# A change to a kernel

A Trainium2 kernel in Tile. Each change is traced through the code before it is run; then its result is given, and at the end why.

## The inputs

From the reference program:

~~~python
D_MODEL = 1024
BATCH = 1
SEQ = 1024
DEPTH = 1
CHUNK = 64
Q_BLOCK = 128
HEAD_DIM = 64
N_RET_HEADS = 8
N_FOX_HEADS = 8
RET_WIDTH = N_RET_HEADS * HEAD_DIM
FOX_WIDTH = N_FOX_HEADS * HEAD_DIM
MIX_WIDTH = RET_WIDTH + FOX_WIDTH
N_MEM = 256
N_XATTN_HEADS = 4
XATTN_HEAD_DIM = D_MODEL // N_XATTN_HEADS
D_FF = -(-8 * D_MODEL // (3 * 256)) * 256
ROPE_BASE = 10000.0
EPS = 1e-6
NEG_INF = -1e30
IN_SIZES = (RET_WIDTH, RET_WIDTH, RET_WIDTH, RET_WIDTH, FOX_WIDTH, FOX_WIDTH, FOX_WIDTH, N_FOX_HEADS)
IN_WIDTH = sum(IN_SIZES)
kernel_name = "hymba_retention_fox_hybrid_block"
_drawn_inputs = setup_inputs
def setup_inputs(seed: int = 0) -> dict:
    key = jax.random.key(seed)
    ks = jax.random.split(key, 24)
    f32 = jnp.float32
    D = D_MODEL
    def w(k, shape, fan_in):
        return jax.random.normal(k, shape, f32) * fan_in ** -0.5
    def gain(k, shape):
        return 1.0 + 0.02 * jax.random.normal(k, shape, f32)
    return {
        "x": jax.random.normal(ks[0], (BATCH, SEQ, D), f32),
        "mem": jax.random.normal(ks[1], (BATCH, N_MEM, D), f32),
        "g_mix": gain(ks[2], (DEPTH, D)),
        "w_in": w(ks[3], (DEPTH, D, IN_WIDTH), D),
        "b_forget": jax.random.uniform(ks[4], (DEPTH, N_FOX_HEADS), f32, 1.0, 4.0),
        "g_ret_out": gain(ks[5], (DEPTH, N_RET_HEADS, HEAD_DIM)),
        "g_fox_q": gain(ks[6], (DEPTH, HEAD_DIM)),
        "g_fox_k": gain(ks[7], (DEPTH, HEAD_DIM)),
        "w_out": w(ks[8], (DEPTH, MIX_WIDTH, D), MIX_WIDTH),
        "g_xattn": gain(ks[9], (DEPTH, D)),
        "w_xq": w(ks[10], (DEPTH, D, D), D),
        "w_xkv": w(ks[11], (DEPTH, D, 2 * D), D),
        "g_mem": gain(ks[12], (DEPTH, D)),
        "g_xq": gain(ks[13], (DEPTH, XATTN_HEAD_DIM)),
        "g_xk": gain(ks[14], (DEPTH, XATTN_HEAD_DIM)),
        "w_xo": w(ks[15], (DEPTH, D, D), D),
        "g_ffn": gain(ks[16], (DEPTH, D)),
        "w_gate": w(ks[17], (DEPTH, D, D_FF), D),
        "w_up": w(ks[18], (DEPTH, D, D_FF), D),
        "w_down": w(ks[19], (DEPTH, D_FF, D), D_FF),
    }
def setup_inputs(seed=0):
    import zlib
    import numpy as np
    out = dict(_drawn_inputs(seed))
    spreads = {}
    factors = {'g_mix': 2.878,
     'g_ret_out': 6.616,
     'g_fox_q': 8.0,
     'g_fox_k': 8.0,
     'g_xattn': 8.0,
     'g_mem': 8.0,
     'g_xq': 8.0,
     'g_xk': 8.0,
     'g_ffn': 11.866}
    for name, (base, spread) in spreads.items():
        noise = np.random.default_rng([zlib.crc32(name.encode()), seed]).standard_normal(out[name].shape)
        drawn = base * np.exp(spread * noise) if base else spread * noise
        out[name] = __import__('jax').numpy.asarray(drawn.astype(out[name].dtype))
    for name, factor in factors.items():
        out[name] = (out[name] * factor).astype(out[name].dtype)
    return out
~~~

## The kernel

This version passes the check below. Parts that the changes do not touch are left out, as marked.

~~~python
import math
from contextlib import ExitStack
import numpy as np
import concourse.bacc as bacc
import concourse.bass as bass
import concourse.tile as tile
from concourse import mybir
from concourse.bass_utils import run_bass_kernel_spmd
F32 = mybir.dt.float32
F32R = mybir.dt.float32r
AF = mybir.ActivationFunctionType
ALU = mybir.AluOpType
AX = mybir.AxisListType
PSUM = bass.MemoryType.PSUM
DRAM = bass.MemoryType.DRAM
P = 128
D = 1024
T = 1024
NT = T // P
KC = D // P
HD = 64
NP_ = 4
RW = 512
M = 256
NX = 4
XD = 256
FF = 2816
NF_ = FF // P
# ... lines 29 to 58 left out
NS = 3
NTP = 2
# ... lines 61 to 74 left out
P_TP = 200
# ... lines 76 to 81 left out
class Driver:
# ... lines 83 to 87 left out
    def spawn(self, gen, delay=0.0):
        self.threads.append([self.now + delay, None, gen])
# ... lines 90 to 101 left out
    def _ready(self, th):
        return th[0] <= self.now and (th[1] is None or th[1]())
    def run(self, main):
        line = [self.now, None, main]
        while line is not None or self.threads:
            th = next((t for t in self.threads if self._ready(t)), None)
            if th is not None:
                if not self._step(th):
                    self.threads.remove(th)
            elif line is not None and self._ready(line):
                if not self._step(line):
                    line = None
            else:
                self.now += 100.0
                if self.now > 5e6:
                    raise AssertionError("the chains wait for each other")
    def take(self, tag, n, hold):
        sl = self.slots.setdefault(tag, [0.0] * n)
        yield lambda: min(sl) <= self.now
        sl[sl.index(min(sl))] = self.now + hold * HOLD
def trace(tc, a, out):
    nc = tc.nc
    ctx = ExitStack()
    drv = Driver()
    def pool(name, bufs=1, side="left", space=None, stack=None):
        kw = dict(name=name, bufs=bufs)
        if space is not None:
            kw["space"] = space
        else:
            kw["side"] = side
        if space != DRAM:
            kw["reuse_waits"] = "tile"
        cm = tc.tile_pool(**kw)
        return (stack or ctx).enter_context(cm)
    mm, act, dve, pol, sp = nc.tensor, nc.scalar, nc.vector, nc.gpsimd, nc.sync
    prio = lambda n: tc.high_priority(offset=n)
    f32 = lambda t: t.bitcast(F32)
    TR = 109.0
    flip = lambda o, x: mm.transpose(o, x, ident)
    act.preload_act_table_set("natural_log_exp_and_others")
    NG = NT // 2
    dram = pool("scratch", space=DRAM)
# ... lines 144 to 149 stand in the diff
    sm = pool("small", 2)
    ps = pool("ps", 1, space=PSUM)
    ps_mm = lambda: ps.tile([P, 512], F32, name="ps_mm", tag="mm", bufs=2)
    ps_s = lambda: ps.tile([P, 512], F32, name="ps_s", tag="s", bufs=NS)
    ps_tp = lambda: ps.tile([P, 4, P], F32, name="ps_tp", tag="tp", bufs=NTP)
# ... lines 155 to 167 stand in the diff
        cvn[0] += 1
        return [bt(i + n, shape, name) for n, name in enumerate(names)]
    wcount = [-1]
    def split_w(raw, shape):
        n = wcount[0] % 8 if wcount[0] >= 0 else 7
        if n < 3:
            hi, lo = (bt(W_AT[n] + i, shape, name) for i, name in enumerate(("w_hi", "w_lo")))
        else:
            hi = wA.tile(shape, F32R, name="w_hi", tag="whi")
            lo = wA.tile(shape, F32R, name="w_lo", tag="wlo")
        if wcount[0] >= 0:
            wcount[0] += 1
        with prio(P_W):
            act.copy(hi, raw)
            dve.tensor_tensor(lo, raw, f32(hi), ALU.subtract)
        return hi, lo
    def fetch_rows(src, k2, width, segs):
        raw = raws.tile([P, 2, 520 if width > 512 else 512], F32, name="raw", tag="raw")
        v = src[k2 * 2 * P:(k2 + 1) * 2 * P, :].rearrange("(k p) c -> p k c", p=P)
        off = 0
        for c0, m, pitch, n in segs:
            if m == 1:
                sp.dma_start(raw[:, :, off:off + n], v[:, :, c0:c0 + n])
            else:
                s0 = c0 % pitch
                for k in range(2):
                    pieces = v[:, k, c0 - s0:c0 - s0 + m * pitch].rearrange("p (s c) -> p s c", s=m)[:, :, s0:s0 + n]
                    sp.dma_start(raw[:, k, off:off + m * n].rearrange("p (s c) -> p s c", s=m), pieces)
            off += m * n
        return raw[:, :, :width]
    def load_rows(src, k2, width, segs):
        return split_w(fetch_rows(src, k2, width, segs), [P, 2, width])
    def load_cols(src, c):
        return [load_rows(src[:, c * 512:(c + 1) * 512], k2, 512, [(0, 1, 0, 512)]) for k2 in range(KC // 2)]
    def load_full(src):
        return [load_cols(src, c) for c in range(2)]
    def prod3(o, xh, xl, wh, wl, first, last):
        mm.matmul(o, xh, wh, start=first, stop=False)
        mm.matmul(o, xh, wl, start=False, stop=False)
        mm.matmul(o, xl, wh, start=False, stop=last)
    def gemm(o, x, w, c0, c1):
        xh, xl = x
        for k in range(KC):
            wh, wl = w[k // 2]
            prod3(o, xh[:, k, :], xl[:, k, :], wh[:, k % 2, c0:c1], wl[:, k % 2, c0:c1], k == 0, k == KC - 1)
            yield 3 * (max(c1 - c0, 256) / 2.4 + 2.5), 0.0
    def rstd(ss, n, inv):
# ... lines 215 to 218 left out
        dve.tensor_scalar(ms, ss, inv, EPS, ALU.mult, ALU.add)
        act.activation(t, ms, AF.Ln)
        act.activation(y, t, AF.Exp, scale=-0.5)
        dve.tensor_tensor(t, ms, y, ALU.mult)
        dve.scalar_tensor_tensor(t, t, -0.5, y, ALU.mult, ALU.mult)
        dve.scalar_tensor_tensor(r, t, 1.5, y, ALU.add, ALU.mult)
        return r
    def transpose_split(src, n, hi, lo):
        for b in range(0, n, 4):
            yield from take_tp(1800)
            tp = ps_tp()
            for j in range(4):
                flip(tp[:, j, :], src[:, (b + j) * P:(b + j + 1) * P])
            with prio(P_TP):
                act.copy(hi[:, b:b + 4, :], tp)
                dve.tensor_tensor(lo[:, b:b + 4, :], tp, f32(hi[:, b:b + 4, :]), ALU.subtract)
            yield 4 * TR, 0.0
    def norm(xt, gbc, xs):
        ss = sm.tile([P, 1], F32, name="ss", tag="ss1")
        act.activation(xs, xt, AF.Square, accum_out=ss)
        r = rstd(ss, 1, 1.0 / D)
        dve.scalar_tensor_tensor(xs, xt, r, gbc, ALU.mult, ALU.mult)
    def bcast(dst, src):
        sp.dma_start(dst, src.unsqueeze(0).to_broadcast([P, D]))
# ... lines 243 to 246 left out
    def chunk_segs(c):
        kind, p = order[c]
        first, n = (0, 4) if kind == "r" else (4, 3)
        segs = [(first * RW + p * P, n, RW, P)]
        if c == 0:
            segs.append((7 * RW, 1, 0, 8))
        width = n * P + (8 if c == 0 else 0)
        return width, segs
    def load_chunk(c):
        if c < len(order):
            weights[c] = [load_rows(a["w_in"], k2, *chunk_segs(c)) for k2 in range(KC // 2)]
    FX = ExitStack()
    foxp = pool("fox", 1, side="right", stack=FX)
    RT = ExitStack()
    retp = pool("ret", 1, side="right", stack=RT)
    xts, hnT = {}, {}
    def x_load(t):
        xts[t] = foxp.tile([P, T], F32, name="xt", tag="s_sb", bufs=4)
        sp.dma_start(xts[t], a["x"][t * P:(t + 1) * P, :])
    def x_scale(t):
        xs = foxp.tile([P, 2, T], F32, name="xs", tag=("kst", "vst")[t % 2], bufs=1)[:, 0, :]
        norm(xts.pop(t), gmix, xs)
        return xs
    def x_parts(t, xs):
# ... lines 271 to 277 stand in the diff
    gg = foxp.tile([P, 2, T], F32, name="gg", tag="fb", bufs=1)
    gmix, grow = gg[:, 0, :], gg[0:1, 1, :]
    sp.dma_start(grow, a["g_mix"].unsqueeze(0))
    sp.dma_start(tri, a["c_tri"])
    ones = tri[0:1, :]
    x_load(0)
    sp.dma_start(ident, a["c_ident"])
    x_load(1)
    first_raw = [fetch_rows(a["w_in"], k2, *chunk_segs(0)) for k2 in range(3)]
    x_load(2)
    dmask = retp.tile([P, 8, P], F32, name="dmask")
    gqt = retp.tile([P, NP_, P], F32, name="gqt")
    kdec = retp.tile([P, 8], F32, name="kdec")
    cdec = retp.tile([P, NP_], F32, name="cdec")
    cs = retp.tile([P, NT, 2, HD // 2], F32, name="cs")
# ... lines 293 to 296 left out
    ff = retp.tile([P, NT, 8], F32, name="ff")
    def load_tables():
        sp.dma_start(cs, a["c_cs"])
        sp.dma_start(gqt, a["c_gq"])
        sp.dma_start(dmask, a["c_dmask"])
        sp.dma_start(kdec, a["c_kdec"])
        sp.dma_start(cdec, a["c_cdec"])
        sp.dma_start(gret, a["g_ret_out"].rearrange("(c h) d -> (h d) c", h=2))
        for half in range(2):
            sp.dma_start(gqk[half * HD:(half + 1) * HD, 0:1], a["g_fox_q"].unsqueeze(1))
            sp.dma_start(gqk[half * HD:(half + 1) * HD, 1:2], a["g_fox_k"].unsqueeze(1))
        dve.tensor_scalar(gqk[:, 0:1], gqk[:, 0:1], -(HD ** -0.5), None, ALU.mult)
        sp.dma_start(bf, a["b_forget"].unsqueeze(0).to_broadcast([P, 8]))
# ... lines 310 to 314 left out
    def ret_gate(p, g, ro, rg):
        n, nh = RG, 2 * RG
        r3 = lambda x: x.rearrange("p t (h d) -> p (t h) d", d=HD)
        fl = lambda x: x.rearrange("p t c -> p (t c)")
        with prio(P_GATE):
            mu = sm.tile([P, nh], F32, name="mu", tag="mu")
            vs = sm.tile([P, nh], F32, name="vs", tag="vs")
            dve.tensor_reduce(mu, r3(ro), AX.X, ALU.add)
            dve.tensor_scalar(mu, mu, 1.0 / HD, None, ALU.mult)
            pol.tensor_tensor(r3(ro), r3(ro), mu.unsqueeze(2).to_broadcast([P, nh, HD]), ALU.subtract)
            sq = retp.tile([P, n, P], F32, name="sq", tag="sq", bufs=1)
            act.activation(fl(sq), fl(ro), AF.Square)
            dve.tensor_reduce(vs, r3(sq), AX.X, ALU.add)
            r = rstd(vs, nh, 1.0 / HD)
            act.activation(fl(sq), fl(rg), AF.Exp, scale=-1.0)
            act.activation(fl(sq), fl(sq), AF.Ln, bias=1.0)
            act.activation(fl(sq), fl(sq), AF.Exp, scale=-1.0)
# ... lines 332 to 336 left out
        tp = ps_tp()
# ... lines 338 to 345 left out
    def ret_tile(p, t, v, rot, ro, prev):
        yield lambda: prev[0] == t
        yield from take_tp(1200)
        tp = ps_tp()
# ... lines 350 to 352 left out
        kT = retp.tile([P, P], F32, name="kT", tag="kT", bufs=2)
# ... lines 354 to 370 left out
        if t < NT - 1:
            yield from take_s(1100)
            kv = ps_s()
# ... lines 374 to 393 left out
    def start(w):
# ... lines 395 to 398 left out
        shape = [P, 2, first_raw[0].shape[2]]
# ... lines 400 to 406 left out
        xs = x_scale(2)
        w.append(split_w(first_raw[3], shape))
        os = [[ps_mm(), ps_mm()], [ps_s(), ps_s()]]
        for k in range(KC):
            wh, wl = w[k // 2]
            for t in range(2):
                xh, xl = hnT[t]
                for n, o in enumerate(os[t]):
                    cols = slice(n * 260, (n + 1) * 260)
# ... lines 416 to 419 left out
    def x_next(t):
        if t + 1 < NT:
            x_load(t + 1)
        xs = x_scale(t)
# ... lines 424 to 512 left out
    def fox_group(p, g, h, qa, qb, kst, vst, fb):
# ... lines 514 to 557 left out
        def transposes(jb):
            yield from take_tp(1500)
            tp = ps_tp()
# ... lines 561 to 572 left out
        def products():
            jb, ph, pl, nu, at = blocks.pop(0)
            yield lambda: drv.now >= at
            for j, u0, cols in ((jb, 0, slice(0, 256)), (jb + 1, 2, slice(0, 256) if nu == 4 else slice(P, 256))):
                u1 = min(u0 + 2, nu)
                last = j == nj - 1
# ... lines 579 to 588 left out
        mine, other = slice(h * HD, (h + 1) * HD), slice((1 - h) * HD, (2 - h) * HD)
# ... lines 590 to 598 left out
    def fox_main(c, p):
# ... lines 600 to 619 left out
        def prep(g, dups):
# ... lines 621 to 623 left out
            for i in range(2):
                t = 2 * g + i
                yield from take_tp(2200)
                tp = ps_tp()
                for j in range(3):
                    flip(tp[:, j, :], dups[i][:, 2 * j:2 * j + 2, :].rearrange("p b d -> p (b d)"))
                cols = slice(t * P, (t + 1) * P)
                act.activation(qa[:, i], tp[:, 0:2, :], AF.Identity, scale=gqk[:, 0:1])
                for h in range(2):
                    r = slice(h * HD, (h + 1) * HD)
                    act.activation(kst[:HD, h, cols], tp[r, 2, :], AF.Identity, scale=gqk[r, 1:2])
                dve.scalar_tensor_tensor(qb[:, i], tp[:, 0:2, :], gqk[:, 0:1], f32(qa[:, i]), ALU.mult, ALU.subtract)
                for h in range(2):
                    r = slice(h * HD, (h + 1) * HD)
                    dve.scalar_tensor_tensor(kst[HD:, h, cols], tp[r, 2, :], gqk[r, 1:2], f32(kst[:HD, h, cols]), ALU.mult, ALU.subtract)
                yield 3 * TR, 0.0
            yield 0.0, 1600.0 + SLACK
            parts[g] = (qa, qb)
        drv.spawn(worker(0))
        drv.spawn(worker(1))
        for g in range(NG):
            fqk = foxp.tile([P, 2, 256], F32, name="fqk", tag="fqk", bufs=1)
            for i in range(2):
                t = 2 * g + i
                o = ps_mm()
                yield from gemm(o[:, :384], hnT[t], w, 0, 384)
                with prio(P_EV):
                    act.copy(fqk[:, i, :], o[:, 0:256])
                    for h in range(2):
# ... lines 653 to 655 left out
                        act.copy(vh, vo)
                        dve.tensor_tensor(vl, vo, f32(vh), ALU.subtract)
                if c == len(order) - 1:
                    hn_free[0] = t + 1
            if g == 0:
                load_chunk(c + 1)
            with prio(P_FQK):
                ss = sm.tile([P, 8], F32, name="ss8", tag="ss8")
                dups = [foxp.tile([P, 6, HD], F32, name="dup", tag="dup", bufs=2) for _ in range(2)]
                for i in range(2):
                    sq = dups[i][:, :4, :]
                    act.activation(sq.rearrange("p a d -> p (a d)"), fqk[:, i, :], AF.Square)
                    dve.tensor_reduce(ss[:, 4 * i:4 * i + 4], sq, AX.X, ALU.add)
                r = rstd(ss, 8, 1.0 / HD)
                for i in range(2):
                    x = fqk[:, i, :].rearrange("p (a d) -> p a d", d=HD)
                    q, k = r[:, 4 * i:4 * i + 2], r[:, 4 * i + 2:4 * i + 4]
                    pol.tensor_tensor(dups[i][:, :4, :].rearrange("p (a b) d -> p a b d", b=2), x[:, :2].unsqueeze(2).to_broadcast([P, 2, 2, HD]),
# ... lines 674 to 680 stand in the diff
    xs_tile = lambda name: st["mx"].tile([P, D], F32, name=name, tag="xs", bufs=1)
    def conv(src, t):
        ot = raws.tile([P, KC, P], F32, name="of", tag="raw")
        sp.dma_start(ot, src[t // 2][:, :, (t % 2) * P:(t % 2 + 1) * P].rearrange("k p t -> p k t"))
        hi, lo = conv_pair([P, KC, P], ("cv_hi", "cv_lo"))
        act.copy(hi, ot)
        dve.tensor_tensor(lo, ot, f32(hi), ALU.subtract)
        return hi, lo, drv.now + CONVT
    def bring(src, done, need, nxt, past, room=lambda t: True):
        for t in range(NT):
            yield lambda: done[t // 2] == need and past[0] >= t - 2 and room(t)
            nxt[t] = conv(src, t)
    def out_proj(nxt, past, w, before, after, tail):
        h = st["h"]
        steps = [(0, 0), (1, 0), (0, 1), (1, 1)] + [(t, c) for t in range(2, NT - 2) for c in range(2)]
        steps += [(NT - 2, 0), (NT - 1, 0), (NT - 2, 1), (NT - 1, 1)]
        for t, c in steps:
            if c == 0:
                before(t)
            yield lambda: t in nxt and drv.now >= nxt[t][2]
            o = ps_mm()
            yield from gemm(o, nxt[t][:2], w[c], 0, 512)
            cols = slice(c * 512, (c + 1) * 512)
            dve.tensor_tensor(h[t][:, cols], o, h[t][:, cols], ALU.add)
            if c == 1:
                past[0] = t + 1
                after(t)
            if (t, c) == (NT - 1, 0):
                tail()
    w_xkv = {0: []}
    def kv_ahead():
        yield lambda: hn_free[0] > 0
        wcount[0] = 0
        for n in range(4):
            yield lambda: hn_free[0] > min(n, 2)
            w_xkv[0].append(load_rows(a["w_xkv"][:, :512], n, 512, [(0, 1, 0, 512)]))
            yield 0.0, 800.0
# ... lines 718 to 724 stand in the diff
        sp.dma_start(gx[:, :, 1], a["g_xk"].rearrange("(c p) -> p c", p=P))
        dve.tensor_scalar(gx[:, :, 0], gx[:, :, 0], XD ** -0.5, None, ALU.mult)
        for t in range(2):
            mt = raws.tile([P, D], F32, name="mt", tag="raw")
            sp.dma_start(mt, a["mem"][t * P:(t + 1) * P, :])
            hi, lo = (bt(8 + 2 * t + i, [P, KC, P], name) for i, name in enumerate(("mem_hi", "mem_lo")))
            ms = xs_tile("ms")
            norm(mt, gmem, ms)
            yield 0.0, 4000.0
            yield from transpose_split(ms, KC, hi, lo)
            memT.append((hi, lo))
    memT = []
# ... lines 737 to 750 stand in the diff
            yield from take_tp(2500)
            tp = ps_tp()
            for h_ in range(2):
                for half in range(2):
                    flip(tp[:, half * 2 + h_, :], kn[:, h_, half * P:(half + 1) * P])
            for half in range(2):
                src = tp[:, half * 2:half * 2 + 2, :]
                dh = kT_hi[:, 2 * c:2 * c + 2, half, t * P:(t + 1) * P]
                dl = kT_lo[:, 2 * c:2 * c + 2, half, t * P:(t + 1) * P]
                act.activation(dh, src, AF.Identity, scale=gx[:, half, 1:2])
                dve.scalar_tensor_tensor(dl, src, gx[:, half, 1:2], f32(dh), ALU.mult, ALU.subtract)
            knl[0] += 1
            yield 4 * TR, 0.0
        yield lambda: len(w_xkv[0]) == 4
        kv_past = [0]
        nxt, past = st["nxt_o"] = {}, [0]
        drv.spawn(bring(o_dram, o_done, 3 * NP_, nxt, past, lambda t: knl[0] == 4 and kv_past[0] >= min(t, 2)))
        for c in range(4):
            w = w_xkv.pop(c)
            for t in range(2):
                yield lambda: len(memT) > t
                o = ps_mm()
                yield from gemm(o, memT[t], w, 0, 512)
                if t == 0:
                    if c < 3:
                        w_xkv[c + 1] = load_cols(a["w_xkv"], c + 1)
                    else:
                        st["w_out"] = load_full(a["w_out"])
                if c >= 2:
                    vh = v_hi[:, t, (c - 2) * 512:(c - 1) * 512]
                    act.copy(vh, o)
                    dve.tensor_tensor(v_lo[:, t, (c - 2) * 512:(c - 1) * 512], o, f32(vh), ALU.subtract)
                else:
# ... lines 784 to 786 left out
                    act.copy(kn.rearrange("p a b -> p (a b)"), o)
                    act.activation(kq, kn, AF.Square)
                    dve.tensor_reduce(ss, kq, AX.X, ALU.add)
                    r = rstd(ss, 2, 1.0 / XD)
                    dve.tensor_tensor(kn, kn, r.unsqueeze(2).to_broadcast([P, 2, XD]), ALU.mult)
                    drv.spawn(k_heads(c, t, kn))
                if c == 3:
                    kv_past[0] = t + 1
    def wout_main():
        yield lambda: "h" in st
        gxa = gbc("gxa")
        bcast(gxa, a["g_xattn"])
        h = st["h"]
        hn = st["hn"] = {}
        def x_norm(t):
            yield lambda: t == 0 or t - 1 in xn_past
            hi, lo = conv_pair([P, KC, P], ("cv_hi", "cv_lo"))
            xs = xs_tile("xs")
# ... lines 805 to 820 left out
    def xattn_main():
        w = st.pop("w_xq")
        hn = st["hn"]
        kT_hi, kT_lo = st["kT"]
        v_hi, v_lo = st["v"]
# ... lines 826 to 828 left out
        def q_heads(t, qn):
# ... lines 830 to 834 left out
            for half in range(2):
                yield from take_tp(1900)
                tp = ps_tp()
# ... lines 838 to 844 left out
        def attend():
            for g in range(NG):
                for x2 in range(2):
# ... lines 848 to 850 left out
                    for i in range(2):
# ... lines 852 to 863 left out
                        mx = sm.tile([P, 2], F32, name="mx", tag="mx")
# ... lines 865 to 874 left out
                    for i in range(2):
                        pt, at = pts[i]
                        yield lambda: drv.now >= at
                        yield from take_tp(1800)
                        tp = ps_tp()
# ... lines 880 to 882 left out
                        cols = slice(i * P, (i + 1) * P)
                        t4 = tp.rearrange("p (y m) t -> p y m t", y=2)
                        act.copy(ph[:, :, :, cols], t4)
                        dve.tensor_tensor(pl[:, :, :, cols], t4, f32(ph[:, :, :, cols]), ALU.subtract)
                        yield 4 * TR, 0.0
                    yield 0.0, 2000.0
                    for y in range(2):
                        x = 2 * x2 + y
                        yield from drv.take("pv", 1, 3200)
                        pv = ps_pv()
                        for half in range(2):
                            c = x * XD + half * P
                            o = pv[:, half * 256:(half + 1) * 256]
                            for mc in range(2):
                                wh, wl = v_hi[:, mc, c:c + P], v_lo[:, mc, c:c + P]
                                mm.matmul(o, wh, ph[:, y, mc, :], start=mc == 0, stop=False)
                                mm.matmul(o, wh, pl[:, y, mc, :], start=False, stop=False)
                                mm.matmul(o, wl, ph[:, y, mc, :], start=False, stop=mc == 1)
                            yield 6 * TR, 0.0
                        ot = xap.tile([P, 2, 256], F32, name="x_ot", tag="x_ot", bufs=2)
                        act.copy(ot.rearrange("p a b -> p (a b)"), pv)
                        sp.dma_start(o2_dram[g][2 * x:2 * x + 2].rearrange("k p t -> p k t"), ot)
                        o2_done[g] += 1
        drv.spawn(attend())
        xq_past = [0]
        nxt, past = st["nxt_o2"] = {}, [0]
        for t in range(NT):
            if t == NT - 2:
                drv.spawn(bring(o2_dram, o2_done, NX, nxt, past, lambda t: xq_past[0] >= min(NT - 2 + t, NT)))
            yield lambda: t in hn
            x = hn.pop(t)
            qn = raws.tile([P, NX, XD], F32, name="qn", tag="raw")
            qsq = xap.tile([P, XD], F32, name="qsq", tag="qsq", bufs=1)
            ss = sm.tile([P, 4], F32, name="ss4", tag="ss4")
            for c in range(2):
                o = ps_mm()
                yield from gemm(o, x, w[c], 0, 512)
                act.copy(qn[:, 2 * c:2 * c + 2, :].rearrange("p a b -> p (a b)"), o)
                for y in range(2):
                    act.activation(qsq, o[:, y * XD:(y + 1) * XD], AF.Square, accum_out=ss[:, 2 * c + y:2 * c + y + 1])
            with prio(P_XA):
                r = rstd(ss, 4, 1.0 / XD)
                dve.tensor_tensor(qn, qn, r.unsqueeze(2).to_broadcast([P, NX, XD]), ALU.mult)
            drv.spawn(q_heads(t, qn))
            xq_past[0] = t + 1
            if t + 3 < NT:
                drv.spawn(st["x_norm"](t + 3))
            if t == NT - 2:
                st["w_xo"] = load_full(a["w_xo"])
    def xo_main():
        w = st.pop("w_xo")
        h = st["h"]
        gff = gbc("gff")
        bcast(gff, a["g_ffn"])
        f_done = st["f_done"] = [0]
        def f_norm(t):
# ... lines 939 to 1029 stand in the diff
            if c == 0:
                drv.spawn(forget_cumsum())
            if c == len(order) - 2:
                drv.slow = SLOW2
                drv.spawn(kv_ahead())
                drv.spawn(mem_ahead())
                drv.spawn(fox_end())
    def whole():
        yield from mixing()
        yield from kv_main()
        drv.slow = SLOW3
# ... lines 1041 to 1047 stand in the diff
NAMES = ["x", "mem", "g_mix", "w_in", "b_forget", "g_ret_out", "g_fox_q", "g_fox_k", "w_out", "g_xattn", "w_xq",
         "w_xkv", "g_mem", "g_xq", "g_xk", "w_xo", "g_ffn", "w_gate", "w_up", "w_down"]
def build(shapes):
    nc = bacc.Bacc("TRN2", target_bir_lowering=False, num_devices=1)
    a = {n: nc.dram_tensor(n, list(s), F32, kind="ExternalInput").ap() for n, s in shapes.items()}
    out = nc.dram_tensor("out", [T, D], F32, kind="ExternalOutput").ap()
    with tile.TileContext(nc) as tc:
        trace(tc, a, out)
    return nc
def arrays(inputs):
    m = {n: np.ascontiguousarray(np.asarray(inputs[n])[0]) for n in NAMES}
    m.update(shape_constants())
    return m
def kernel(**inputs):
    m = arrays(inputs)
    nc = build({n: v.shape for n, v in m.items()})
    r = run_bass_kernel_spmd(nc, [m], core_ids=[0])
    return r.results[0]["out"].reshape(1, T, D)
~~~

## The check

Each version is built for the chip and then run in the instruction-level simulator with its race detector on. The run must end, and the outputs must be finite and agree with the reference within bounds. A version can fail by a data race, a semaphore race, a deadlock, NaN or inf, wrong values, a read of memory that it has not written, or a refusal by the build. The simulator fills memory that was never written with NaN and refuses most reads of bytes that still belong to an earlier tile. Tile gives a tile its slot at its first write; tiles of one tag take their slots in the order in which the code first writes them, while other ready work may be reordered; a deadlock over slots is found when the kernel is built. The race detector takes semaphore waits and drains, with what follows from them, as order. Queue order serves between TensorE's matmuls and transposes, except in the row-tile case below; on another engine it does not order a compute instruction's write after an earlier compute instruction's read, whatever the distance. It also counts as data races, when nothing orders them, two engines on one PSUM bank and 32-partition quadrant, reads included; two matmuls from different row tiles of one tiling mode into one bank and quadrant; and two Pool instructions in which different Q7 cores both read or both write the same 16 partitions, the cores being counted from each operand's start partition. A wait on an engine's compute instruction covers its earlier compute instructions. Most reads of SBUF or PSUM bytes last written under another tensor's name are refused, padding included.

## Change 1, to the kernel above

~~~diff
--- before.py
+++ after.py
@@ -144,6 +144,9 @@
     o_dram = [dram.tile([KC, P, 2 * P], F32, name=f"o_dram{g}") for g in range(NG)]
     o2_dram = [dram.tile([KC, P, 2 * P], F32, name=f"o2_dram{g}") for g in range(NG)]
     f_dram = dram.tile([8, T], F32, name="f_dram")
+    GROUPS = [[list(range(f, f + n)), list(range(f + n, f + 2 * n))] for f, n in ((0, 3), (6, 3), (12, 3), (18, 2))]
+    a_dram = [[dram.tile([len(fs), P, T], F32, name=f"a_dram{g}_{i}") for i, fs in enumerate(h)] for g, h in enumerate(GROUPS)]
+    h_dram = dram.tile([NT, P, D], F32, name="h_dram")
     base = pool("base")
     raws = pool("raws", 3)
     ident = base.tile([P, P], F32, name="ident")
@@ -155,13 +158,16 @@
     ps_pv = lambda: ps.tile([P, 512], F32, name="ps_pv", tag="pv", bufs=1)
     take_s = lambda hold: drv.take("s", NS, hold)
     take_tp = lambda hold: drv.take("tp", NTP, hold)
-    wA = pool("wA", 5)
-    big = pool("big", 1)
+    halves_stack = ExitStack()
+    halves = pool("halves", 1, stack=halves_stack)
+    half = lambda i, shape, name: halves.tile(shape, F32R, name=name, tag=f"half{i}", bufs=1)
+    LW = ExitStack()
+    wA = pool("wA", 5, stack=LW)
+    big = pool("big", 1, stack=LW)
     more = [None]
     bt = lambda i, shape, name: (big if i < 8 else more[0]).tile(shape, F32R, name=name, tag=f"b{i}", bufs=1)
-    eight = lambda name: big.tile([P, 8, 1024], F32R, name=name, tag="eight", bufs=1)
     W_AT, CONV_AT = (0, 2, 4), (6, 8, 10)
-    hn_last = eight("hn_last")
+    hn_last = [half(i, [P, 4, 1024], "hn_last") for i in range(2)]
     cvn = [0]
     def conv_pair(shape, names):
         i = CONV_AT[cvn[0] % 3]
@@ -271,7 +277,7 @@
         if t < 4:
             hi, lo = (bt(2 * t + i, [P, KC, P], name) for i, name in enumerate(("hn_hi", "hn_lo")))
         else:
-            hi, lo = (hn_last[:, 2 * (t - 4) + i, :].rearrange("p (k c) -> p k c", c=P) for i in range(2))
+            hi, lo = (hn_last[(t - 4) // 2][:, 2 * (t % 2) + i, :].rearrange("p (k c) -> p k c", c=P) for i in range(2))
         yield from transpose_split(xs, KC, hi, lo)
         hnT[t] = (hi, lo)
     tri = retp.tile([P, P], F32, name="tri")
@@ -674,7 +680,7 @@
                                       q.unsqueeze(2).unsqueeze(3).to_broadcast([P, 2, 2, HD]), ALU.mult)
                     pol.tensor_tensor(dups[i][:, 4:, :], x[:, 2:], k.unsqueeze(2).to_broadcast([P, 2, HD]), ALU.mult)
             drv.spawn(prep(g, dups))
-    XA = ExitStack()
+    XA, HP, R12 = ExitStack(), ExitStack(), ExitStack()
     st = {}
     gx = base.tile([P, 2, 2], F32, name="gx")
     gbc = lambda name: st["mx"].tile([P, D], F32, name=name, tag="gbc", bufs=1)
@@ -718,7 +724,7 @@
     def mem_ahead():
         yield lambda: ret_done[0] == NP_ * NG
         RT.close()
-        st["mx"] = more[0] = pool("mx", 1)
+        st["mx"] = more[0] = pool("mx", 1, stack=LW)
         gmem = gbc("gmem")
         bcast(gmem, a["g_mem"])
         sp.dma_start(gx[:, :, 0], a["g_xq"].rearrange("(c p) -> p c", p=P))
@@ -737,14 +743,14 @@
     def fox_end():
         yield lambda: fox_left[0] == 0 and hn_free[0] == NT
         FX.close()
-        hp = pool("h", 1, side="right")
+        hp = pool("h", 1, side="right", stack=HP)
         h = [hp.tile([P, D], F32, name=f"h{t}") for t in range(NT)]
         st["h"] = h
     def kv_main():
-        kv = eight("kv")
-        kT_hi, kT_lo = st["kT"] = [kv[:, 2 * i:2 * i + 2, :].rearrange("p a (b m) -> p (a b) m", m=M)
+        kv = [half(i, [P, 4, 1024], "kv") for i in range(2)]
+        kT_hi, kT_lo = st["kT"] = [kv[0][:, 2 * i:2 * i + 2, :].rearrange("p a (b m) -> p (a b) m", m=M)
                                    .rearrange("p (x f) m -> p x f m", f=2) for i in range(2)]
-        v_hi, v_lo = st["v"] = [kv[:, 4 + 2 * i:6 + 2 * i, :] for i in range(2)]
+        v_hi, v_lo = st["v"] = [kv[1][:, 2 * i:2 * i + 2, :] for i in range(2)]
         knl = [0]
         def k_heads(c, t, kn):
             yield 0.0, 4000.0
@@ -939,91 +945,262 @@
             yield lambda: f_done[0] >= t
             xs = xs_tile("xs")
             norm(h[t], gff, xs)
+            sp.dma_start(h_dram[t], h[t])
             yield 0.0, 4500.0
             cols = slice((t % 4) * P, (t % 4 + 1) * P)
-            yield lambda: "fh" in st
-            yield from transpose_split(xs, KC, st["fh"][t // 4][:, :, cols], st["fl"][t // 4][:, :, cols])
+            yield lambda: "xr" in st
+            for b in range(2):
+                yield from take_tp(2200)
+                tp = ps_tp()
+                for j in range(4):
+                    flip(tp[:, j, :], xs[:, (4 * b + j) * P:(4 * b + j + 1) * P])
+                with prio(P_TP):
+                    act.copy(st["xr"][t // 4][:, 4 * b:4 * b + 4, cols], tp)
+                    if t < 4:
+                        hi, lo = st["x1"][b][:, :4, cols], st["x1"][b][:, 4:, cols]
+                        act.copy(hi, tp)
+                        dve.tensor_tensor(lo, tp, f32(hi), ALU.subtract)
+                yield 4 * TR, 0.0
             f_done[0] += 1
             yield 0.0, 2000.0
         def opened():
             yield lambda: all(n == NX for n in o2_done)
             XA.close()
-            hn3 = pool("hn3", 1, side="right")
-            f0 = eight("f0").rearrange("p a (b c) -> p (a b) c", c=512)
-            st["fh"] = [f0[:, :KC, :], hn3.tile([P, KC, 512], F32R, name="fh1")]
-            st["fl"] = [f0[:, KC:, :], hn3.tile([P, KC, 512], F32R, name="fl1")]
+            xrp = pool("xr", 1, side="right", stack=R12)
+            st["x1"] = [half(i, [P, 8, 512], "x1") for i in range(2)]
+            st["xr"] = [xrp.tile([P, KC, 512], F32, name=f"xr{i}") for i in range(2)]
         drv.spawn(opened())
-        yield from out_proj(*st.pop("nxt_o2"), w, lambda t: None, lambda t: drv.spawn(f_norm(t)), ffn_weights)
-    GROUP = 2
-    def load_gu(src, f):
+        yield from out_proj(*st.pop("nxt_o2"), w, lambda t: None, lambda t: drv.spawn(f_norm(t)), first_gates)
+    AHEAD = 3
+    def load_gate(f):
         raw = raws.tile([P, KC, P], F32, name="raw", tag="raw")
-        sp.dma_start(raw, src[:, f * P:(f + 1) * P].rearrange("(k p) c -> p k c", p=P))
+        sp.dma_start(raw, a["w_gate"][:, f * P:(f + 1) * P].rearrange("(k p) c -> p k c", p=P))
         return split_w(raw, [P, KC, P])
-    def ffn_weights():
-        st["w_gu"] = {f: (load_gu(a["w_gate"], f), load_gu(a["w_up"], f)) for f in range(1)}
-    def load_down(f):
-        raw = raws.tile([P, D], F32, name="raw", tag="raw")
-        sp.dma_start(raw, a["w_down"][f * P:(f + 1) * P, :])
-        return split_w(raw, [P, D])
-    def ffn_main():
-        h, f_done = st["h"], st["f_done"]
-        ws = st.pop("w_gu")
-        for f in range(1, GROUP):
-            ws[f] = (load_gu(a["w_gate"], f), load_gu(a["w_up"], f))
+    def first_gates():
+        st["gates"] = [load_gate(f) for f in range(AHEAD)]
+    def into(q, terms, first):
+        n = len(terms)
+        for k, (wh, wl, xh, xl) in enumerate(terms):
+            mm.matmul(q, wh, xh, start=first and k == 0, stop=False, skip_group_check=True)
+            mm.matmul(q, wh, xl, start=False, stop=False, skip_group_check=True)
+            mm.matmul(q, wl, xh, start=False, stop=k == n - 1, skip_group_check=True)
+            yield 700.0, 0.0
+    W1, RR = ExitStack(), ExitStack()
+    def hidden_main():
+        f_done = st["f_done"]
+        x1, xr = st["x1"], st["xr"]
+        A = {"P1": (x1[0][:, :4], x1[0][:, 4:]), "P2": (x1[1][:, :4], x1[1][:, 4:])}
+        alpha, beta, gamma, p1, s1, u2, q5, at = ({} for _ in range(8))
+        pp, wp = [None], [None]
+        def step(f, what, w):
+            xh, xl = A[what]
+            terms = [(w[0][:, k], w[1][:, k], xh[:, k], xl[:, k]) for k in range(4)]
+            if what == "P1":
+                alpha[f] = ps_s()
+                yield from into(alpha[f], terms, True)
+                ab = raws.tile([P, 2, 512], F32, name="p1", tag="raw") if f < AHEAD else pp[0].tile([P, 2, 512], F32, name="p1", tag="p1")
+                p1[f], s1[f] = ab[:, 0, :], ab[:, 1, :]
+                act.copy(p1[f], alpha[f])
+            elif what == "P2":
+                beta[f] = ps_mm()
+                yield from into(beta[f], terms, True)
+                dve.tensor_tensor(s1[f], beta[f], p1[f], ALU.add)
+                if f >= AHEAD:
+                    act.activation(s1[f], s1[f], AF.Silu)
+            elif what == "Q5":
+                gamma[f] = ps_tp().rearrange("p a b -> p (a b)")
+                yield from into(gamma[f], terms, True)
+                q5[f] = pp[0].tile([P, 512], F32, name="q5", tag="q5")
+                act.copy(q5[f], gamma[f])
+                if f < AHEAD:
+                    act.activation(s1[f], s1[f], AF.Silu)
+            elif what == "P6":
+                yield from into(alpha[f], terms, False)
+                u2[f] = pp[0].tile([P, 512], F32, name="u2", tag="u2")
+                act.copy(u2[f], alpha[f])
+            elif what == "P7":
+                yield from into(alpha[f], terms, False)
+                at[f] = pp[0].tile([P, T], F32, name="at", tag="at")
+                dve.tensor_tensor(at[f][:, 512:], q5.pop(f), alpha[f], ALU.subtract)
+            elif what == "Q3":
+                yield from into(gamma[f], terms, True)
+                c = at[f] if f in at else None
+                if c is None:
+                    c = at[f] = pp[0].tile([P, T], F32, name="at", tag="at")
+                dve.tensor_tensor(c[:, :512], gamma.pop(f), u2.pop(f), ALU.subtract)
+                dve.tensor_tensor(c[:, :512], c[:, :512], s1.pop(f), ALU.mult)
+            else:
+                yield from into(alpha[f], terms, False)
+                s2 = pp[0].tile([P, 512], F32, name="s2", tag="s2")
+                act.activation(s2, alpha.pop(f), AF.Silu)
+                c = at.pop(f)
+                dve.tensor_tensor(c[:, 512:], c[:, 512:], s2, ALU.mult)
+                for g, hs in enumerate(GROUPS):
+                    for i, fs in enumerate(hs):
+                        if f in fs:
+                            sp.dma_start(a_dram[g][i][fs.index(f)], c)
         yield lambda: f_done[0] >= 4
-        fh, fl_ = st["fh"], st["fl"]
-        sn, dn = [0], [0]
-        def gate_up(f, half, aT):
-            o = []
-            yield lambda: f_done[0] >= 4 * half + 4
-            for wt, get in zip(ws[f], (ps_s, ps_mm)):
-                q = get()
-                for k in range(KC):
-                    prod3(q, wt[0][:, k, :], wt[1][:, k, :], fh[half][:, k, :], fl_[half][:, k, :], k == 0, k == KC - 1)
-                    yield 650.0, 0.0
-                o.append(q)
-            if not aT:
-                aT.extend(conv_pair([P, T], ("a_hi", "a_lo")))
-            ah, al = aT
-            sn[0] += 1
-            s = (xs_tile, gbc)[sn[0] % 2]("sg")[:, :512]
-            act.activation(s, o[0], AF.Silu)
-            dve.tensor_tensor(s, o[1], s, ALU.mult)
+        for f in range(AHEAD):
+            gh, gl = st["gates"][f]
+            yield from step(f, "P1", (gh[:, :4], gl[:, :4]))
+            yield from step(f, "P2", (gh[:, 4:], gl[:, 4:]))
+        yield lambda: f_done[0] == NT
+        LW.close()
+        wp[0] = pool("ffn_x", 1, stack=W1)
+        x11, x12, x21, x22 = (xr[i // 2][:, 4 * (i % 2):4 * (i % 2) + 4, :] for i in range(4))
+        def operand(name, raw):
+            hi, lo = (wp[0].tile([P, 4, 512], F32R, name=f"{name}{i}") for i in ("h", "l"))
+            act.copy(hi, raw)
+            dve.tensor_tensor(lo, raw, f32(hi), ALU.subtract)
+            return hi, lo
+        tmp = ExitStack()
+        s12 = pool("ffn_s", 1, stack=tmp).tile([P, 4, 512], F32, name="s12")
+        dve.tensor_tensor(s12, x21, x22, ALU.subtract)
+        A["Q5"] = operand("s1", s12)
+        pol.tensor_tensor(x21, x11, x21, ALU.subtract)
+        dve.tensor_tensor(s12, s12, x11, ALU.subtract)
+        A["P6"] = operand("s2", s12)
+        dve.tensor_tensor(x12, x12, s12, ALU.add)
+        A["Q3"] = operand("s4", x12)
+        A["P7"] = operand("s3", x21)
+        A["Q4"] = operand("x22", x22)
+        tmp.close()
+        R12.close()
+        HP.close()
+        rr = pool("ffn_w", 1, side="right", stack=RR)
+        pp[0] = pool("ffn_t", 1, stack=W1)
+        seq = []
+        for f in range(AHEAD):
+            seq += [(f, "P6"), (f, "Q3"), (f, "P7"), (f + 1, "Q5" if f + 1 < AHEAD else "P1"), (f, "Q4")]
+        seq.insert(0, (0, "Q5"))
+        for f in range(AHEAD, NF_):
+            seq += [(f, p) for p in ("P1", "Q5", "P6", "P2", "P7", "Q3", "Q4") if (f, p) not in seq]
+        raw, t13, t2 = {}, {}, {}
+        def load_w(f):
+            raw[f] = r = rr.tile([P, 4, 4, P], F32, name="raw_w", tag="raw_w", bufs=2)
+            for b, (src, k) in enumerate((("w_gate", 0), ("w_up", 0), ("w_up", 1), ("w_gate", 1))):
+                sp.dma_start(r[:, b], a[src][k * 512:(k + 1) * 512, f * P:(f + 1) * P].rearrange("(k p) c -> p k c", p=P))
+        def weights_of(f, what):
+            r = raw[f]
+            if what == "Q5":
+                t13[f] = rr.tile([P, 2, 4, P], F32, name="t13", tag="t13", bufs=1)
+                pol.tensor_tensor(t13[f], r[:, 0:2], r[:, 1:3], ALU.add)
+                x = t13[f][:, 0]
+            elif what == "P6":
+                x = t2[f] = rr.tile([P, 4, P], F32, name="t2", tag="t2", bufs=1)
+                pol.tensor_tensor(x, t13[f][:, 0], r[:, 2], ALU.add)
+            elif what == "Q4":
+                x = rr.tile([P, 4, P], F32, name="t4", tag="t4", bufs=1)
+                pol.tensor_tensor(x, t2.pop(f), r[:, 3], ALU.add)
+            elif what == "P7":
+                x = t13.pop(f)[:, 1]
+            else:
+                x = r[:, {"P1": 0, "P2": 3, "Q3": 2}[what]]
+            hi = rr.tile([P, 4, P], F32R, name="w_hi", tag="wh", bufs=RING)
+            lo = rr.tile([P, 4, P], F32R, name="w_lo", tag="wl", bufs=RING)
+            act.copy(hi, x)
+            dve.tensor_tensor(lo, x, f32(hi), ALU.subtract)
+            if what == "Q4" and f + 2 < NF_:
+                load_w(f + 2)
+            return hi, lo
+        load_w(0)
+        load_w(1)
+        made = []
+        for n, (f, what) in enumerate(seq):
+            while len(made) < min(n + RING - 2, len(seq)):
+                made.append(weights_of(*seq[len(made)]))
+            yield from step(f, what, made[n])
+            made[n] = None
+    RING = 10
+    def down_main():
+        h = {}
+        RR.close()
+        W1.close()
+        halves_stack.close()
+        dl = pool("down_l", 1)
+        dr = pool("down_r", 1, side="right")
+        raw, tmp = {}, {}
+        def load(g, name):
+            fs = GROUPS[g][(int(name[2]) if name[0] == "A" else int(name[1])) - 1]
+            half = (int(name[1]) if name[0] == "A" else int(name[2])) - 1
             cols = slice(half * 512, (half + 1) * 512)
-            act.copy(ah[:, cols], s)
-            dve.tensor_tensor(al[:, cols], s, f32(ah[:, cols]), ALU.subtract)
-        def down(fs, aT, wd, last):
-            for t in range(NT):
-                for c in range(2):
-                    dn[0] += 1
-                    q = ps_pv() if dn[0] % 3 == 0 else ps_tp().rearrange("p a b -> p (a b)")
-                    cols = slice(c * 512, (c + 1) * 512)
-                    rows = slice(t * P, (t + 1) * P)
-                    for n, f in enumerate(fs):
-                        prod3(q, aT[n][0][:, rows], aT[n][1][:, rows], wd[n][0][:, cols], wd[n][1][:, cols], n == 0, n == len(fs) - 1)
-                        yield 650.0, 0.0
-                    dve.tensor_tensor(h[t][:, cols], h[t][:, cols], q, ALU.add)
-                    if last:
-                        sp.dma_start(out[t * P:(t + 1) * P, cols], h[t][:, cols])
-        pending = None
-        for f0 in range(0, NF_, GROUP):
-            fs = list(range(f0, min(f0 + GROUP, NF_)))
-            aT = [[] for _ in fs]
-            if f0 == 0:
-                for half in range(2):
-                    for n, f in enumerate(fs):
-                        yield from gate_up(f, half, aT[n])
+            x = dr.tile([P, 3, 512], F32, name="raw_d", tag="raw_d", bufs=10)[:, :len(fs)]
+            if name[0] == "A":
+                i = GROUPS[g].index(fs)
+                sp.dma_start(x, a_dram[g][i][:, :, cols].rearrange("g p t -> p g t"))
             else:
-                for n, f in enumerate(fs):
-                    ws[f] = (load_gu(a["w_gate"], f), load_gu(a["w_up"], f))
-                    for half in range(2):
-                        yield from gate_up(f, half, aT[n])
-                    if n == 0 and pending:
-                        yield from down(*pending, False)
-                        pending = None
-            wd = [load_down(f) for f in fs]
-            pending = (fs, aT, wd)
-        yield from down(*pending, True)
+                sp.dma_start(x, a["w_down"][fs[0] * P:(fs[-1] + 1) * P, cols].rearrange("(g p) c -> p g c", p=P))
+            raw[g, name] = x
+        def combine(g, name, x, y, op):
+            t = tmp[g, name] = dl.tile([P, 3, 512], F32, name="st", tag="st", bufs=4)[:, :len(GROUPS[g][0])]
+            pol.tensor_tensor(t, x, y, op)
+        def split(x):
+            hi, lo = (dl.tile([P, 3, 512], F32R, name=f"op{i}", tag="op", bufs=12)[:, :x.shape[1]] for i in range(2))
+            act.copy(hi, x)
+            dve.tensor_tensor(lo, x, f32(hi), ALU.subtract)
+            return hi, lo
+        LOADS = {"P1": ("A11", "B11"), "Q5": ("A21", "A22", "B12"), "P6": ("B22",), "Q3": ("A12",), "P2": ("B21",)}
+        PRODUCTS = ("P1", "Q5", "P6", "Q3", "P7", "P2", "Q4")
+        def operands(g, what):
+            r = lambda name: raw[g, name]
+            t = lambda name: tmp[g, name]
+            if what == "P1":
+                return split(r("A11")) + split(r("B11"))
+            if what == "Q5":
+                combine(g, "S1", r("A21"), r("A22"), ALU.subtract)
+                combine(g, "T1", r("B11"), r("B12"), ALU.add)
+                return split(t("S1")) + split(t("T1"))
+            if what == "P6":
+                combine(g, "S2", t("S1"), r("A11"), ALU.subtract)
+                combine(g, "T2", t("T1"), r("B22"), ALU.add)
+                return split(t("S2")) + split(t("T2"))
+            if what == "Q3":
+                combine(g, "S4", r("A12"), t("S2"), ALU.add)
+                return split(t("S4")) + split(r("B22"))
+            if what == "P7":
+                combine(g, "S3", r("A11"), r("A21"), ALU.subtract)
+                combine(g, "T3", r("B12"), r("B22"), ALU.add)
+                return split(t("S3")) + split(t("T3"))
+            if what == "P2":
+                return split(r("A12")) + split(r("B21"))
+            combine(g, "T4", t("T2"), r("B21"), ALU.add)
+            return split(r("A22")) + split(t("T4"))
+        banks = [[ps_s(), ps_s(), ps_s(), ps_pv()], [ps_mm(), ps_mm()] + [ps_tp().rearrange("p a b -> p (a b)") for _ in range(2)]]
+        seq = [(g, p) for g in range(len(GROUPS)) for p in PRODUCTS]
+        loads = [(g, x) for g, p in seq for x in LOADS.get(p, ())]
+        for x in loads[:8]:
+            load(*x)
+        loaded = 8
+        made = []
+        for n, (g, what) in enumerate(seq):
+            while len(made) < min(n + 3, len(seq)):
+                m, pm = seq[len(made)]
+                made.append(operands(m, pm))
+                if m + 1 < len(GROUPS):
+                    k = {"Q5": 2, "P6": 2, "P7": 4, "P2": 6, "Q4": 8}.get(pm, 0)
+                    while loaded < 8 * (m + 1) + k:
+                        load(*loads[loaded])
+                        loaded += 1
+            if n == 0:
+                for t in range(NT):
+                    h[t] = dl.tile([P, D], F32, name=f"hh{t}")
+                    sp.dma_start(h[t], h_dram[t])
+            ah, al, bh, bl = made[n]
+            made[n] = None
+            main, other = banks[g % 2], banks[1 - g % 2]
+            qs = other if what in ("Q5", "Q3", "P2") else main
+            for i in range(4):
+                rows = slice(i * P, (i + 1) * P)
+                terms = [(ah[:, k, rows], al[:, k, rows], bh[:, k], bl[:, k]) for k in range(ah.shape[1])]
+                yield from into(qs[i], terms, what in ("P1", "Q5", "P2"))
+                h11, h12, h21, h22 = (h[i + 4 * y][:, z * 512:(z + 1) * 512] for y in range(2) for z in range(2))
+                o, op = {"P1": (h11, ALU.add), "Q5": (h22, ALU.add), "P6": (h12, ALU.subtract), "Q3": (h12, ALU.add),
+                         "P7": (h22, ALU.subtract), "P2": (h11, ALU.add), "Q4": (h21, ALU.add)}[what]
+                dve.tensor_tensor(o, o, qs[i], op)
+                if g == len(GROUPS) - 1 and what in ("Q3", "P7", "P2", "Q4"):
+                    y, z = {"Q3": (0, 1), "P7": (1, 1), "P2": (0, 0), "Q4": (1, 0)}[what]
+                    t = i + 4 * y
+                    sp.dma_start(out[t * P:(t + 1) * P, z * 512:(z + 1) * 512], o)
     def mixing():
         for c, (kind, p) in enumerate(order):
             yield from (ret_main if kind == "r" else fox_main)(c, p)
@@ -1041,7 +1218,8 @@
         yield from wout_main()
         yield from xattn_main()
         yield from xo_main()
-        yield from ffn_main()
+        yield from hidden_main()
+        yield from down_main()
     with tc.manual_schedule(engines={mybir.EngineType.PE}):
         drv.run(whole())
     ctx.close()
~~~

### Trace

1. Hunks in order.
 - Scratch: adds `GROUPS`, the DRAM tiles `a_dram` ([3 or 2, 128, 1024]) and `h_dram`.
 - Pools: `eight` becomes two 16 KiB tags `half0`, `half1` in `halves`; `wA`, `big`, `mx` go on stack `LW`.
 - `x_parts`: `hn_last` is indexed through two tiles.
 - `XA`, `HP`, `R12` stacks are made; the h pool goes on `HP`.
 - `kv_main`: K in half 0, V in half 1.
 - `f_norm`/`opened`: h is stored to DRAM, `xr` (raw transposed) and `x1` (split, t < 4) are filled.
 - FFN: replaced by `hidden_main` and `down_main`, which use seven-product 2x2 schemes, PSUM tags s, mm, tp, pv, and new pools `ffn_x`, `ffn_s`, `ffn_t`, `ffn_w`, `down_l`, `down_r`.

2. `hn_last` indices. t=4: tile 0, rows 0 and 1. t=5: tile 0, rows 2 and 3. t=6: tile 1, rows 0 and 1. t=7: tile 1, rows 2 and 3. Every hi/lo pair is distinct. For K, `kv[0][:, 0:2]` and `kv[0][:, 2:4]` each hold 2048 elements, which is 4·2·256, so the view fits. V uses the same halves of `kv[1]`. These indices match.

3. `f_norm`. For b in 0..1 four blocks are flipped, so `xr[t//4][:, 4b:4b+4, cols]` gets k blocks 4b to 4b+3. For t < 4, `x1[b]` gets hi in rows 0:4 and lo in rows 4:8. `A["P1"]` reads `x1[0][:, :4]` and `x1[0][:, 4:]`, all four column blocks of which are written once `f_done[0] >= 4`. Each is written under its own name before it is read.

4. Could closing pools upset stack order? `LW` unwinds mx, big, wA on the left, leaving halves. `tmp` closes above `ffn_x`; on the right R12 (xr) closes, then HP (h). The order is last in, first out on both sides.

5. Space in `hidden_main`, per partition: halves 32768, `ffn_x` 10·8192 = 81920, `ffn_t` (p1 4096, q5 2048, u2 2048, at 4096, s2 2048) 14336, `ffn_w` (raw_w 16384, t13 4096, t2 2048, t4 2048, ring 10·4096 = 40960) 65536, raws 3·4160 = 12480. That is 207040 bytes against about 212,800, with ident 512 besides. The remaining bytes, about 5,300, must hold `gx`, `gqk` and the small pool, part of whose tags are left out. Nothing printed exceeds it.

6. PSUM slots. The AHEAD loop takes `alpha[0..2]`, all three s slots. `(3,"P1")` asks for a fourth, which needs `alpha[0]` finished; `(0,"Q4")` stands earlier in `seq`, so the slot comes free. `gamma` for f=1 comes after `(0,"Q3")`. The weight ring of 10 with 8 made ahead, and `t13`, `t2` with one slot each, are consumed in `seq` order: `(0,P7)` before `(1,Q5)`, `(0,Q4)` before `(1,P6)`. No slot cycle appears.

7. Algebra of the gate side, with G0, U0, U1, G1 the four weight blocks. `s12` = x21−x22, S2 = x21−x22−x11, S3 = x11−x21, S4 = x12+S2; T1 = G0+U0, T2 = T1+U1, T3 = U0+U1, T4 = T2+G1. P1+P2 = x11·G0+x12·G1, the first token half of the gate. P1+P6+P7 = x21·G0 − x22·(G0+U0+U1); adding Q4 gives x21·G0+x22·G1. Up, second half: Q5 − (P1+P6+P7) = x21·U0+x22·U1. All right.

8. Up, first half: is `gamma − u2` x11·U0+x12·U1? Q3 − (P1+P6) = x12·U1+x11·U0 − (x21−x22)(G0+U0). The remainder is exactly −Q5, so the bank must still hold Q5 when Q3 is added. The code reads `yield from into(gamma[f], terms, True)`, so the first matmul has `start=True`. The Trainium skill's PSUM page says a `first_mm` matmul clears the bits of its bank and overwrites; all 512 columns are replaced. Q5 is lost, and half the hidden values are wrong. `down_main` by contrast starts only for `("P1", "Q5", "P2")` and keeps Q5 under Q3.

9. Tile `at`, for f < AHEAD. `seq` for f=0 runs (0,Q5), (0,P6), (0,Q3), (0,P7), (1,Q5), (0,Q4).
 - Q3: `f in at` is false, so `c = at[f] = pp[0].tile([P, T], ... tag="at")`, and `c[:, :512]` is written.
 - P7: `at[f] = pp[0].tile([P, T], F32, name="at", tag="at")` is unconditional. A second tile replaces the first in the dictionary, and only `at[f][:, 512:]` is written.
 - Q4: `c = at.pop(f)` is the second tile. `c[:, 512:]` is multiplied by s2, then `sp.dma_start(a_dram[g][i][fs.index(f)], c)` reads all 1024 columns.

 Could something write columns 0:512 of that second tile? Only the Q3 branch writes `[:, :512]`, and for f=0 it ran before. So the DMA reads 512 columns never written under this tile's name. With `bufs=1` they hold the earlier tile's bytes, and such a read is refused.

10. Middle trip, f=3: `("P1","Q5","P6","P2","P7","Q3","Q4")` has P7 before Q3, so Q3 finds `f in at` and fills the left half. Last trip, f=21: the same order. The unwritten read therefore strikes f = 0, 1, 2, and f=0 meets it first.

11. Remaining places. `down_main`'s signs repeat step 7's scheme: h21 takes P1+P6+P7+Q4 in the main bank, h22 gets Q5 minus P1+P6+P7, h12 gets Q5+Q3 minus (P1+P6). GpSimd's operands (`t13`, `st`, `raw_d` among them) are all SBUF, as PSUM is barred to it. Output rows 0 to 7 and both column halves are stored once, after the last group's final addend.

12. Weighing. Two faults are certain on every schedule: the lost Q5 (finite wrong values, seen only at the output comparison) and the half-written `at` tile (met at the first store to `a_dram`, in the middle of the run). The second comes first. The forecast is a refused read of bytes that the second `at` tile never wrote.

Verdict before the run: it reads memory that it has not written, or goes out of bounds (chance of passing: 2 in 100).

### Result

The version read memory that it had not written, or went out of bounds.

~~~text
RuntimeError: Attempt to read data for sbuf tensor at_10928 (id: 1735) accessed memory that's potentially conflicting with
  - at_10902 (line 1029, 
~~~

## Trying a fix

Step 9 found this fault: `at_10902`, cited at line 1029, is the tile allocated under Q3, and `at_10928` is P7's replacement; the message is cut after that line. P7 must keep an existing tile. Step 8's lost Q5 also needs repair: Q3 must continue its bank.

~~~diff
--- before.py
+++ after.py
@@ -1021,8 +1021,9 @@
             elif what == "P7":
                 yield from into(alpha[f], terms, False)
-                at[f] = pp[0].tile([P, T], F32, name="at", tag="at")
+                if f not in at:
+                    at[f] = pp[0].tile([P, T], F32, name="at", tag="at")
                 dve.tensor_tensor(at[f][:, 512:], q5.pop(f), alpha[f], ALU.subtract)
             elif what == "Q3":
-                yield from into(gamma[f], terms, True)
+                yield from into(gamma[f], terms, False)
                 c = at[f] if f in at else None
                 if c is None:
~~~

Whichever of Q3 and P7 comes first now allocates the one `at` tile, and both halves are written before Q4 stores it. Q3 adds onto Q5 in the held `gamma` bank, which gives x11·U0+x12·U1. No slot or space total grows. `down_main` has not yet been reached in a run; its signs and slot counts agree on paper, so the remaining risk is a hidden race or error bound there. Chance of passing: 88 in 100.

The patched version passed the check.

The patched version passed in the simulator; it was not run on a chip. The patch cures both faults: each f gets one `at` tile with both halves written, and Q3 adds onto Q5. The bank then holds Q5+Q3, not yet x11·U0+x12·U1 as the try says; that value comes when `u2`, which is P1+P6, is subtracted. No overlap and no part of the change is given up, and no order is added. The two edits ran together, so neither was tested alone. The output comparison now covers `down_main` too. No other printed place needs mending.

## Why change 1 failed

Two rules decide the case. The check refuses most reads of bytes last written under another tensor's name. By the Trainium skill's PSUM page, a `first_mm` matmul overwrites its output, so a product meant to be added onto what its bank holds must not start a new group.

Before the change, `gate_up` filled `aT` only under `if not aT:`, so both halves went into one pair of tiles. Each of its products was a complete sum of its own, started at `k == 0`, and nothing had to survive in the bank.

By the code, the naming fault alone is only the checker's objection: with `bufs=1` both tiles share the same bytes, nothing overwrites columns 0:512 in between, and the store would carry Q3's own result (not run). From the lost Q5 a chip would compute wrong first-half values (not run). The `False` removes that.

The trace in hindsight. The forecast was right, and step 9 decided it. The recount agrees: the pools counted in step 5 sum to 207040 bytes, the seven-product algebra leaves exactly −Q5 in the first-half up product, and the order for f = 3 to 21 puts P7 before Q3. Step 5 leaves part of the small pool open, its tags being left out; the run reached an `at` read, so the build found space. Step 8's lost Q5 follows from the code, and the patched version no longer has it, though the failing run stopped before any comparison could show it.

To carry over. When a tile is filled by two branches, run every order the schedule list gives them: a branch that always allocates drops the half written under the earlier tile. When a product is to be added onto a bank, check that its first matmul does not start a new group.
